# A change to a kernel

A Trainium2 kernel in Tile. Each change is traced through the code before it is run; then its result is given, and at the end why.

## The inputs

From the reference program:

~~~python
D_MODEL = 2048
BATCH = 1
SEQ = 512
DEPTH = 1
N_META = 16
BLOCK = 128
N_PAD = BLOCK - N_META
WINDOW = 128
ATT_HEADS = 16
ATT_KV_HEADS = 4
ATT_GROUP = ATT_HEADS // ATT_KV_HEADS
ATT_HEAD_DIM = D_MODEL // 32
ATT_WIDTH = ATT_HEADS * ATT_HEAD_DIM
ATT_KV_WIDTH = ATT_KV_HEADS * ATT_HEAD_DIM
ML_HEADS = 4
ML_V_DIM = D_MODEL // 8
ML_QK_DIM = ML_V_DIM // 2
ML_WIDTH = ML_HEADS * ML_V_DIM
ML_QK_WIDTH = ML_HEADS * ML_QK_DIM
CONV_WIDTH = 4
GATE_SOFTCAP = 15.0
IN_SIZES = (ATT_WIDTH, ATT_KV_WIDTH, ATT_KV_WIDTH,
            ML_QK_WIDTH, ML_QK_WIDTH, ML_WIDTH,
            ML_WIDTH, ML_HEADS, ML_HEADS)
IN_COLS = sum(IN_SIZES)
MIX_WIDTH = ATT_WIDTH + ML_WIDTH
D_FF = 4 * D_MODEL
N_BUCKETS = 32
MAX_DISTANCE = 128
EPS = 1e-6
NEG = -1e30
kernel_name = "hymba_swa_sink_mlstm_sqrelu"
_drawn_inputs = setup_inputs
def setup_inputs(seed: int = 0) -> dict:
    key = jax.random.key(seed)
    ks = jax.random.split(key, 16)
    f32 = jnp.float32
    nrm = lambda k, shape, s: jax.random.normal(k, shape, f32) * s
    return {
        "x": nrm(ks[0], (BATCH, SEQ, D_MODEL), 1.0),
        "meta_tokens": nrm(ks[1], (N_META, D_MODEL), 1.0),
        "w_in": nrm(ks[2], (DEPTH, D_MODEL, IN_COLS), D_MODEL ** -0.5),
        "conv_w": nrm(ks[3], (DEPTH, CONV_WIDTH, 2 * ML_QK_WIDTH), CONV_WIDTH ** -0.5),
        "conv_b": nrm(ks[4], (DEPTH, 2 * ML_QK_WIDTH), 0.01),
        "b_igate": nrm(ks[5], (DEPTH, ML_HEADS), 0.1),
        "b_fgate": jnp.linspace(3.0, 6.0, ML_HEADS, dtype=f32)[None] + nrm(ks[6], (DEPTH, ML_HEADS), 0.1),
        "attn_sinks": nrm(ks[7], (DEPTH, ATT_HEADS), 0.5),
        "rel_bias": nrm(ks[8], (N_BUCKETS, ATT_HEADS), 0.5),
        "mh_norm": 1.0 + nrm(ks[9], (DEPTH, ML_WIDTH), 0.02),
        "w_out": nrm(ks[10], (DEPTH, MIX_WIDTH, D_MODEL), MIX_WIDTH ** -0.5),
        "norm_mix": 1.0 + nrm(ks[11], (DEPTH, D_MODEL), 0.02),
        "norm_mlp": 1.0 + nrm(ks[12], (DEPTH, D_MODEL), 0.02),
        "w_up": nrm(ks[13], (DEPTH, D_MODEL, D_FF), D_MODEL ** -0.5),
        "w_down": nrm(ks[14], (DEPTH, D_FF, D_MODEL), D_FF ** -0.5),
        "norm_final": 1.0 + nrm(ks[15], (D_MODEL,), 0.02),
    }
def setup_inputs(seed=0):
    import zlib
    import numpy as np
    out = dict(_drawn_inputs(seed))
    spreads = {}
    factors = {'conv_b': 64.0,
     'b_igate': 25.133,
     'attn_sinks': 185.72,
     'mh_norm': 64.652,
     'norm_mix': 4.198,
     'norm_mlp': 10.885,
     'norm_final': 20.753}
    for name, (base, spread) in spreads.items():
        noise = np.random.default_rng([zlib.crc32(name.encode()), seed]).standard_normal(out[name].shape)
        drawn = base * np.exp(spread * noise) if base else spread * noise
        out[name] = __import__('jax').numpy.asarray(drawn.astype(out[name].dtype))
    for name, factor in factors.items():
        out[name] = (out[name] * factor).astype(out[name].dtype)
    return out
~~~

## The kernel

This version passes the check below. Parts that the changes do not touch are left out, as marked.

~~~python
import math
from contextlib import ExitStack
import numpy as np
import concourse.bass as bass
import concourse.tile as tile
from concourse import mybir
from concourse._compat import with_exitstack
F32 = mybir.dt.float32
F32R = mybir.dt.float32r
AF = mybir.ActivationFunctionType
ALU = mybir.AluOpType
PSUM = bass.MemoryType.PSUM
DRAM = bass.MemoryType.DRAM
P = 128
D = 2048
KT = D // P
SEQ = 512
NB = SEQ // P
META = 16
TOK = META + SEQ
HALF = TOK // 2
HEADS = 16
KV = 4
GRP = 4
HD = 64
MH = 4
MV = 256
FF = 8192
NBUCKET = 32
MAXDIST = 128
EPS = 1e-6
NEG = -1e30
NA0 = 4
WARM = 5
NQ = FF // P // 2
HTOK = SEQ // 2
NS_ = 3
MAN = {mybir.EngineType.PE}
ORDER = (0, 1, 3, 4, 6, 5, 2)
VL = 384
VM = 144
Q0, K0, V0, MQ0, MK0, MV0, MO0, G0 = 0, 1024, 1280, 1536, 2048, 2560, 3584, 4608
C_GMIX, C_GMLP, C_MH, C_CW, C_CB, C_SINK, C_GB, C_II = 0, 16, 32, 40, 72, 80, 96, 104
C_ID, C_TRI, C_MASK, C_ONE = 112, 240, 368, 496
C_N = 624
def q_columns():
    cols = []
    for ct in range(8):
        p, g = divmod(ct, GRP)
        for half in range(2):
            h = (2 * p + half) * GRP + g
            cols += list(range(h * HD, (h + 1) * HD))
    return np.array(cols)
def distance_onehot():
    exact = NBUCKET // 2
    d = np.arange(256)
    ratio = np.maximum(d, exact).astype(np.float32) / np.float32(exact)
    large = exact + (
        np.log(ratio) / np.float32(math.log(MAXDIST / exact)) * np.float32(NBUCKET - exact)
    ).astype(np.int32)
    bucket = np.where(d < exact, d, np.minimum(large, NBUCKET - 1))
    oh = np.zeros((P, VL + VM), np.float32)
    for i in range(VL):
        dist = i - 127
        oh[bucket[dist] if 0 <= dist < 128 else NBUCKET, i] = 1.0
    for i in range(VM):
        oh[bucket[i], VL + i] = 1.0
    return oh
@with_exitstack
def hybrid_layer(ctx, tc, io, out):
    nc = tc.nc
    pe, act, dve, pool, sync = nc.tensor, nc.scalar, nc.vector, nc.gpsimd, nc.sync
    cpool = ctx.enter_context(tc.tile_pool(name="cpool", bufs=1))
    wpool = ctx.enter_context(tc.tile_pool(name="wpool", bufs=3))
    xpool = ctx.enter_context(tc.tile_pool(name="xpool", bufs=1))
    gps = ctx.enter_context(tc.tile_pool(name="gps", bufs=4, space=PSUM))
    aps = ctx.enter_context(tc.tile_pool(name="aps", bufs=4, space=PSUM))
    dpool = ctx.enter_context(tc.tile_pool(name="dpool", bufs=1, space=DRAM))
    def bank(shape=(P, 512)):
        return gps.tile(list(shape), F32, tag="g", name="g")
    def abank(shape=(P, 512)):
        return aps.tile(list(shape), F32, tag="a", name="a")
    def xslot(i, shape):
        return xpool.tile(list(shape), F32R, tag=f"s{i}", name=f"s{i}")
    cst = cpool.tile([P, C_N], F32, name="cst")
# ... lines 86 to 93 left out
    mhalf = cpool.tile([P, 8], F32, name="mhalf")
    pool.memset(mhalf[:], -0.5)
    def split(dst_hi, dst_lo, src):
        act.copy(dst_hi, src)
        dve.tensor_tensor(out=dst_lo, in0=src, in1=dst_hi.bitcast(F32), op=ALU.subtract)
    def raw_tile():
        return wpool.tile([P, 2048], F32, tag="raw", name="raw", bufs=2)
    def hi_lo():
        hi = wpool.tile([P, 1024], F32R, tag="whi", name="whi")
        lo = wpool.tile([P, 1024], F32R, tag="wlo", name="wlo")
        return hi, lo
    def units(src):
        raw = raw_tile()
        sync.dma_start(out=raw[:], in_=src)
        for u in range(2):
            hi, lo = hi_lo()
            split(hi[:], lo[:], raw[:, u * 1024 : (u + 1) * 1024])
            yield hi, lo
    def rsqrt_mean(ssq, n, name, width, eps=None):
        v = cpool.tile([P, width], F32, name=name)
        if eps is None:
            pool.tensor_scalar(out=v[:], in0=ssq, scalar1=1.0 / n, scalar2=EPS, op0=ALU.mult, op1=ALU.add)
        else:
            pool.tensor_scalar(out=v[:], in0=ssq, scalar1=1.0 / n, scalar2=None, op0=ALU.mult)
            pool.tensor_tensor(out=v[:], in0=v[:], in1=eps, op=ALU.add)
        pool.tensor_tensor(out=v[:], in0=v[:], in1=mhalf[:, :width], op=ALU.pow)
        return v
    b1 = ExitStack()
    bpool = b1.enter_context(tc.tile_pool(name="bpool", bufs=1))
    qa = [bpool.tile([P, GRP, SEQ], F32, name=f"qa{p}") for p in range(2)]
    mq = bpool.tile([P, MH, SEQ], F32, name="mq")
    mk = bpool.tile([P, MH, TOK], F32, name="mk")
    rbc = bpool.tile([P, TOK], F32, name="rbc")
    xh, xl = [None] * KT, [None] * KT
    wtile = iter(range(64))
    def gemm_wide(bank=bank):
        ps = [bank((P, HALF)) for _ in range(2)]
        for u, (hi, lo) in enumerate(units(io["w1"][next(wtile)])):
# ... lines 132 to 141 left out
    def gemm_real():
        ps = bank()
        for u, (hi, lo) in enumerate(units(io["w1"][next(wtile)])):
            for j in range(8):
                kt = 8 * u + j
                wh, wl = hi[:, j * P : (j + 1) * P], lo[:, j * P : (j + 1) * P]
                xhr, xlr = xh[kt][:, META:], xl[kt][:, META:]
                pe.matmul(ps[:], wh, xhr, start=kt == 0, stop=False)
                pe.matmul(ps[:], wh, xlr, start=False, stop=False)
                pe.matmul(ps[:], wl, xhr, start=False, stop=kt == KT - 1)
        return ps
    groups = [(0, 1), (1, 1)] + [(k, 2) for k in range(2, KT, 2)]
    with tc.tile_pool(name="a0", bufs=1) as a0:
        ps0 = [bank() for _ in range(NA0)]
        warm = a0.tile([P, 256], F32, name="warm", tag="dg")
        dve.memset(warm[:], 0.0)
        act.copy(mhalf[:, :1], mhalf[:, 1:2])
        for _ in range(WARM):
            pe.matmul(ps0[0][:, :256], warm[:, :P], warm[:], start=True, stop=True)
        ssq = cpool.tile([P, NB + 1], F32, name="ssq")
        pool.memset(ssq[:], 1.0)
        def square_sums(b):
            n = P if b < NB else META
            xt = a0.tile([P, D], F32, name="xtok", bufs=2)
            sync.dma_start(out=xt[:n], in_=io["x"][b * P : (b + 1) * P] if b < NB else io["meta"])
            act.activation(xt[:n], xt[:n], AF.Square, accum_out=ssq[:n, b : b + 1])
        for k0, kn in groups:
            xr = a0.tile([P, kn, TOK], F32, name=f"xr{k0}")
# ... lines 170 to 200 left out
        dg = a0.tile([P, NB + 1, P], F32, name="dg", tag="dg")
# ... lines 202 to 210 left out
        rb = a0.tile([P, HEADS], F32, name="rb")
# ... lines 212 to 214 left out
        oh = a0.tile([P, VL + VM], F32, name="oh")
        sync.dma_start(out=oh[:], in_=io["oh"])
        vec = a0.tile([HEADS, VL + VM], F32, name="vec")
# ... lines 218 to 221 left out
        vdram = dpool.tile([HEADS, VL + VM], F32, name="vdram")
        sync.dma_start(out=vdram[:], in_=vec[:])
    def evac_q(ps, ct):
        p, g = divmod(ct, GRP)
        dve.scalar_tensor_tensor(
            out=qa[p][:, g], in0=ps[:], scalar=HD**-0.5, in1=rbc[:, META:], op0=ALU.mult, op1=ALU.mult
        )
    for ct in range(NA0):
        evac_q(ps0[ct], ct)
    def scale_rows(dst, ps):
        for s in range(2):
            sl = slice(s * HALF, (s + 1) * HALF)
            dve.tensor_tensor(out=dst[:, sl], in0=ps[s][:], in1=rbc[:, sl], op=ALU.mult)
    attn = ExitStack()
    apool = attn.enter_context(tc.tile_pool(name="apool", bufs=1, reuse_waits="tile"))
    vtok = apool.tile([P, NB, KV * HD], F32, name="vtok")
    vm = [apool.tile([P, KV * HD], F32, name=f"vm{i}") for i in range(2)]
    kz = {}
    def k_tile(p, ps):
        ks = apool.tile([P, TOK], F32, name="ks", tag="kv_t", bufs=1)
        scale_rows(ks, ps)
        for half in range(2):
            z = apool.tile([P, 832], F32, name=f"kz{p}{half}", tag=f"kz{half}", bufs=2)
# ... lines 245 to 252 left out
    def v_tile(p):
        ps = gemm_wide()
        vs = apool.tile([P, TOK], F32, name="vs", tag="kv_t", bufs=1)
        vx = apool.tile([P, 240], F32, name="vx", tag="pt", bufs=4)
# ... lines 257 to 269 left out
    def load_bias(p):
        b0 = apool.tile([P, 2 * GRP, 144], F32, name="b0")
        bb = apool.tile([P, 2 * GRP, 272], F32, name="bb")
        h0 = 2 * p * GRP
        W = VL + VM
        base = vdram[:]
        def win(off, pstep, n):
            return bass.AP(
                tensor=base.tensor, offset=base.offset + h0 * W + off,
                ap=[[pstep, P], [W, 2 * GRP], [1, n]],
            )
# ... lines 281 to 285 left out
    def attend(p, n):
# ... lines 287 to 290 left out
        for half in range(2):
            kv = 2 * p + half
            pr = apool.tile([P, GRP, width], F32, name="pr", tag="pr", bufs=2)
            st = apool.tile([P, 5, GRP], F32, name="st", tag="st", bufs=4)
# ... lines 295 to 324 left out
        for ci, (c0, v) in enumerate(chunks):
            pts = []
            for half in range(2):
# ... lines 328 to 330 left out
                pt = apool.tile([P, GRP * P], F32, name="pt", tag="pt", bufs=4)
# ... lines 332 to 343 left out
    def conv_tile(c):
        ps = gemm_wide()
        r = bpool.tile([P, TOK + 3], F32, name="cr", tag="cr", bufs=2)
        y = bpool.tile([P, TOK], F32, name="cy", tag="cy", bufs=1)
# ... lines 348 to 369 left out
    NS = NB + 1
    gt = {}
    def gate_tile():
        gr = bpool.tile([P, KT * 8], F32, name="gr")
        gw = bpool.tile([P, KT, 16], F32R, name="gw")
# ... lines 375 to 378 left out
        ps = [bank((P, HALF)) for _ in range(2)]
        for kt in range(KT):
# ... lines 381 to 386 left out
        g16 = bpool.tile([16, TOK], F32, name="g16", tag="cy", bufs=1)
# ... lines 388 to 390 left out
        tp = abank((P, NS, 8))
# ... lines 392 to 395 left out
        G = bpool.tile([P, NS, 8], F32, name="G")
# ... lines 397 to 404 left out
        def small(name):
            return bpool.tile([P, NS, MH], F32, name=name)
        li, lf, t1, t2, z, z2, acc = (small(f"gt{i}") for i in range(7))
# ... lines 408 to 431 left out
        b_, cb, wc, eb = (bpool.tile([P, NS * MH], F32, name=n) for n in ("gb_", "gcb", "gwc", "geb"))
# ... lines 433 to 439 left out
    def open_mlstm(mpool):
        ml["pool"] = mpool
        ml["v"] = mpool.tile([P, NB, MH, MV + 1], F32, name="mv1")
        ml["vm"] = mpool.tile([META, MH, MV + 1], F32, name="mvm")
        ml["C"] = mpool.tile([P, MH, MV + 1], F32, name="C")
        dve.memset(ml["v"][:, :, :, MV:], 1.0)
        dve.memset(ml["vm"][:, :, MV:], 1.0)
    def mv_tile(c):
        h, half = divmod(c, 2)
        ps = gemm_wide()
        vs = ml["pool"].tile([P, TOK], F32, name="mvs", bufs=1)
        scale_rows(vs, ps)
        t = abank((P, NB, P))
        for b in range(NB):
            pe.transpose(t[:, b], vs[:, META + b * P : META + (b + 1) * P], ident)
        act.copy(ml["v"][:, :, h, half * P : (half + 1) * P], t[:])
        t = abank((META, P))
        pe.transpose(t[:], vs[:, :META], ident)
        act.copy(ml["vm"][:, h, half * P : (half + 1) * P], t[:])
    def state_update(s):
# ... lines 460 to 464 left out
        kw = ml["pool"].tile([P, MH, P], F32, name="kw", bufs=1)
        v = ml["vm"] if s == 0 else ml["v"][:, s - 1]
        C = ml["C"]
# ... lines 468 to 480 left out
    def mlstm_block(n):
# ... lines 482 to 485 left out
        db = mp.tile([P, MH, P], F32, name="db", bufs=1)
# ... lines 487 to 493 left out
        e = mp.tile([P, MH, P], F32, name="e", bufs=1)
        qs = mp.tile([P, MH, P], F32, name="qs", bufs=1)
# ... lines 496 to 507 left out
        num = mp.tile([P, MH, MV + 1], F32, name="num", bufs=1)
        st = mp.tile([P, 3, MH], F32, name="mst", bufs=2)
        junk = mp.tile([P, MV], F32, name="mjunk", bufs=1)
# ... lines 511 to 542 left out
    def hm_raw(c):
        h, half = divmod(c, 2)
        return mk[:, h, META:] if half else mq[:, h]
    def mo_evac(c, ps):
        g = ml["pool"].tile([P, SEQ], F32, name=f"mo{c}")
        dve.tensor_tensor(out=g[:], in0=ps[:], in1=rbc[:, META:], op=ALU.mult)
        act.activation(g[:], g[:], AF.Sigmoid)
        return g
# ... lines 551 to 560 left out
    for c in range(8):
        conv_tile(c)
        if c < NB:
            attend(1, c)
    attn.close()
    mls = ExitStack()
    open_mlstm(mls.enter_context(tc.tile_pool(name="mpool", bufs=1, reuse_waits="tile")))
    for c in range(8):
# ... lines 569 to 571 left out
    for c in range(8):
        gates.append(mo_evac(c, gemm_real()))
        if c < NB:
            mlstm_block(c)
    ah, al = [None] * KT, [None] * KT
    for kt in range(KT):
        ah[kt], al[kt] = xslot(2 * kt, (P, SEQ)), xslot(2 * kt + 1, (P, SEQ))
        if kt < 8:
            src = qa[kt // GRP][:, kt % GRP]
        else:
            c = kt - 8
            src = gates[c][:]
            dve.scalar_tensor_tensor(
                out=src, in0=hm_raw(c), scalar=mhn[:, c : c + 1], in1=src, op0=ALU.mult, op1=ALU.mult
            )
        split(ah[kt][:], al[kt][:], src)
    mls.close()
    b1.close()
    NJ = 4
    KQ = KT // 2
    hdram = dpool.tile([NB, P, D], F32, name="hdram")
    fdram = [dpool.tile([P, 4 * HTOK], F32, name=f"fd{i}") for i in range(NQ)]
    ssh = cpool.tile([P, NB, NJ], F32, name="ssh")
    def square_sum(junk, b, j, src):
        act.activation(junk, src, AF.Square, accum_out=ssh[:, b, j : j + 1])
    def tok_gemm(ps, stat, hi, lo, kts, first, last):
        for j, kt in enumerate(kts):
            wh, wl = hi[:, j * 512 : (j + 1) * 512], lo[:, j * 512 : (j + 1) * 512]
            for b in range(NB):
                a, c = stat(kt, b)
                pe.matmul(ps[b][:], a, wh, start=kt == first, stop=False)
                pe.matmul(ps[b][:], a, wl, start=False, stop=False)
                pe.matmul(ps[b][:], c, wh, start=False, stop=kt == last)
    def mix_stat(kt, b):
        t = slice(b * P, (b + 1) * P)
        return ah[kt][:, t], al[kt][:, t]
    b2s = ExitStack()
    b2 = b2s.enter_context(tc.tile_pool(name="b2", bufs=1, reuse_waits="tile"))
    yh, yl = {}, {}
    for j in range(NJ):
        for p in range(7):
            if j < 2:
                yh[p, j] = b2.tile([P, 2, HTOK], F32R, name=f"yh{p}_{j}")
                yl[p, j] = b2.tile([P, 2, HTOK], F32R, name=f"yl{p}_{j}")
    def sum_tile():
        return b2.tile([P, 1024], F32, name="s", tag="s", bufs=NS_)
    NC = 8
    FK = FF // P // NC
    FQ = FK // 2
    fq = {}
    def f_parts(i, src):
        s0 = i % (FQ + 2) * 4
        fq[i] = [[xslot(s0 + 2 * h + n, (P, 2, HTOK)) for n in range(2)] for h in range(2)]
        src = src.rearrange("p (a b c) -> p a b c", a=2, b=2)
        for h, (a, a2) in enumerate(fq[i]):
            split(a[:], a2[:], src[:, h])
    def up_quad(quad):
        raws = []
        for i in range(2):
            if quad % 2:
                raw = b2b.tile([P, 2048], F32, name=f"raw{i}")
            else:
                raw = raw_tile()
            sync.dma_start(out=raw[:], in_=io["w3"][quad, i])
            raws.append(raw)
        x11, x12 = raws[0][:, :1024], raws[0][:, 1024:]
        x22, x21 = raws[1][:, :1024], raws[1][:, 1024:]
        s1, s2, s3, s4 = (sum_tile() for _ in range(4))
        nb = abank if quad % 2 else bank
        pa, pb, pc = (nb((P, 2, HTOK)) for _ in range(3))
        pd = nb((P, HTOK))
        def operand(src):
            w = hi_lo()
            split(w[0][:], w[1][:], src)
            return w
        def product(p, w, out, q0=0, q1=KQ):
            for q in range(q0, q1):
                wh, wl = (t[:, q * P : (q + 1) * P] for t in w)
                ah_, al_ = yh[p, q // 2][:, q % 2], yl[p, q // 2][:, q % 2]
                pe.matmul(out, wh, ah_, start=q == 0, stop=False)
                pe.matmul(out, wh, al_, start=False, stop=False)
                pe.matmul(out, wl, ah_, start=False, stop=q == KQ - 1)
        pp2, pp6 = pa[:, 1], pd[:]
        def w_sum(dst, in0, in1, op):
            dve.tensor_tensor(out=dst[:], in0=in0, in1=in1, op=op)
        if quad == 0:
            pp2, pp6 = pp6, pp2
            w_sum(s1, x21, x22, ALU.add)
            w_sum(s2, s1[:], x11, ALU.subtract)
            w_sum(s4, x12, s2[:], ALU.subtract)
            early = [(p, operand(src), o) for p, src, o in ((0, x11, pa[:, 0]), (1, x12, pp2), (2, s4[:], pc[:, 1]))]
            yield
            product(*early[0], 0, 2)
            yield
            for (p, w, o), q0 in zip(early, (2, 0, 0)):
                product(p, w, o, q0, KQ - 2)
            yield
            for p, w, o in early:
                product(p, w, o, KQ - 2, KQ)
            product(4, operand(s1[:]), pb[:, 1])
            product(3, operand(x22), pc[:, 0])
            w_sum(s3, x11, x21, ALU.subtract)
            product(6, operand(s3[:]), pb[:, 0])
            product(5, operand(s2[:]), pp6)
        else:
            product(0, operand(x11), pa[:, 0])
            product(1, operand(x12), pp2)
            product(3, operand(x22), pc[:, 0])
            w_sum(s1, x21, x22, ALU.add)
            w_sum(s2, s1[:], x11, ALU.subtract)
            product(4, operand(s1[:]), pb[:, 1])
            w_sum(s3, x11, x21, ALU.subtract)
            product(6, operand(s3[:]), pb[:, 0])
            w_sum(s4, x12, s2[:], ALU.subtract)
            product(5, operand(s2[:]), pp6)
            product(2, operand(s4[:]), pc[:, 1])
        if quad == NQ - 1:
            for i in range(0, FQ, 2):
                raw = raw_tile()
                for u in range(2):
                    part = raw[:, u * 1024 : (u + 1) * 1024]
                    sync.dma_start(out=part, in_=fdram[i + u][:])
                    f_parts(i + u, part)
        d = b2b.tile([P, 4, HTOK], F32, name="d", bufs=2)
        sb = b2b.tile([P, HTOK], F32, name="sb")
        u2 = b2b.tile([P, 1, HTOK], F32, name="u2")
        u = b2b.tile([P, 2, HTOK], F32, name="u")
        act.copy(sb[:], pa[:, 0])
        dve.tensor_tensor(out=d[:, 0], in0=sb[:], in1=pp2, op=ALU.add)
        dve.tensor_tensor(out=u2[:, 0], in0=sb[:], in1=pp6, op=ALU.add)
        dve.tensor_tensor(out=u[:], in0=u2[:].to_broadcast([P, 2, HTOK]), in1=pb[:], op=ALU.add)
        dve.tensor_tensor(out=d[:, 3], in0=u[:, 0], in1=pb[:, 1], op=ALU.add)
        dve.tensor_tensor(out=d[:, 1:3], in0=u[:], in1=pc[:], op=ALU.add)
        act.activation(d[:], d[:], AF.Relu)
        act.activation(d[:], d[:], AF.Square)
        act.dma_start(out=fdram[quad][:], in_=d[:].rearrange("p a b -> p (a b)"))
    first_quad = up_quad(0)
    with tc.tile_pool(name="b2a", bufs=1, reuse_waits="tile") as b2a:
        for j in range(NJ):
            cols = slice(j * 512, (j + 1) * 512)
            ps = [bank() for _ in range(NB)]
            hs = []
            for r in range(4):
                for u, (hi, lo) in enumerate(units(io["w2"][j, r])):
                    k0 = 4 * r + 2 * u
                    tok_gemm(ps, mix_stat, hi, lo, (k0, k0 + 1), 0, KT - 1)
                hs.append(b2a.tile([P, 512], F32, name=f"hs{r}", bufs=2))
                sync.dma_start(out=hs[r][:], in_=io["x"][r * P : (r + 1) * P, cols])
                if j > 0:
                    pool.tensor_scalar(
                        out=hs[r][:], in0=hs[r][:], scalar1=sc[:, r : r + 1], scalar2=1.0, op0=ALU.mult, op1=ALU.mult
                    )
            y = b2a.tile([P, 4, SEQ], F32, name="y")
            if j == 0:
                for b in range(NB):
                    dve.tensor_tensor(out=hs[b][:], in0=ps[b][:], in1=hs[b][:], op=ALU.add)
                    square_sum(y[:, 3], b, j, hs[b][:])
                sc = rsqrt_mean(ssh[:, :, 0], 512, "sc", NB)
                for b in range(NB):
                    dve.tensor_scalar(
                        out=hs[b][:], in0=hs[b][:], scalar1=sc[:, b : b + 1], scalar2=None, op0=ALU.mult
                    )
                epss = cpool.tile([P, NB], F32, name="epss")
                pool.tensor_tensor(out=epss[:], in0=sc[:], in1=sc[:], op=ALU.mult)
                pool.tensor_tensor(out=ssh[:, :, 0], in0=ssh[:, :, 0], in1=epss[:], op=ALU.mult)
                pool.tensor_scalar(out=epss[:], in0=epss[:], scalar1=EPS, scalar2=None, op0=ALU.mult)
            else:
                for b in range(NB):
                    dve.scalar_tensor_tensor(
                        out=hs[b][:], in0=ps[b][:], scalar=sc[:, b : b + 1], in1=hs[b][:], op0=ALU.mult, op1=ALU.add
                    )
            for b in range(NB):
                sync.dma_start(out=hdram[b, :, cols], in_=hs[b][:])
            ts = [abank((P, NB, P)) for _ in range(4)]
            def transposes(i, bs):
                for b in bs:
                    pe.transpose(ts[i][:, b], hs[b][:, i * P : (i + 1) * P], ident)
            if j == NJ - 1:
                with tc.manual_schedule(engines=MAN):
                    next(first_quad)
                    for i in range(4):
                        transposes(i, (0, 1))
                    next(first_quad)
                    for i in range(4):
                        transposes(i, (2, 3))
                    next(first_quad)
            else:
                for i in range(4):
                    transposes(i, range(NB))
            for i in range(4):
                kt = 4 * j + i
                src = ts[i][:].rearrange("p a b -> p (a b)")
                act.activation(y[:, i], src, AF.Copy, scale=gmlp[:, kt : kt + 1])
            if j >= 2:
                for i, p in enumerate(ORDER):
                    yh[p, j] = xslot(4 * i + 2 * (j - 2), (P, 2, HTOK))
                    yl[p, j] = xslot(4 * i + 2 * (j - 2) + 1, (P, 2, HTOK))
            y11, y12 = y[:, 0:2, :HTOK], y[:, 0:2, HTOK:]
            y21, y22 = y[:, 2:4, :HTOK], y[:, 2:4, HTOK:]
            t1, t2, t4 = (b2a.tile([P, 2, HTOK], F32, name=f"t{i}")[:] for i in range(3))
            t3 = y12
            split(yh[0, j][:], yl[0, j][:], y11)
            split(yh[1, j][:], yl[1, j][:], y21)
            split(yh[2, j][:], yl[2, j][:], y22)
            dve.tensor_tensor(out=t1, in0=y12, in1=y11, op=ALU.subtract)
            dve.tensor_tensor(out=t2, in0=y22, in1=t1, op=ALU.subtract)
            dve.tensor_tensor(out=t4, in0=y21, in1=t2, op=ALU.subtract)
            dve.tensor_tensor(out=t3, in0=y22, in1=y12, op=ALU.subtract)
            for p, src in ((4, t1), (3, t4), (6, t3), (5, t2)):
                split(yh[p, j][:], yl[p, j][:], src)
            if j > 0:
                for b in range(NB):
                    square_sum(y[:, 3], b, j, hs[b][:])
    ss2 = cpool.tile([P, NB], F32, name="ss2")
    dve.tensor_reduce(out=ss2[:], in_=ssh[:], op=ALU.add, axis=mybir.AxisListType.X)
    rstd2 = rsqrt_mean(ss2[:], D, "rstd2", NB, epss[:])
    r2 = cpool.tile([P, NB], F32, name="r2")
    pool.tensor_tensor(out=r2[:], in0=rstd2[:], in1=rstd2[:], op=ALU.mult)
    pool.tensor_tensor(out=r2[:], in0=r2[:], in1=sc[:], op=ALU.mult)
    with tc.tile_pool(name="b2b", bufs=1, reuse_waits="tile") as b2b:
        for _ in first_quad:
            pass
        for quad in range(1, NQ):
            for _ in up_quad(quad):
                pass
    b2s.close()
    b3 = ctx.enter_context(tc.tile_pool(name="b3", bufs=1, reuse_waits="tile"))
    h1 = [None] * NB
    nf = None
    def add_mlp(ps, b, cols):
        dve.scalar_tensor_tensor(
            out=h1[b][:, cols], in0=ps[:], scalar=r2[:, b : b + 1], in1=h1[b][:, cols],
            op0=ALU.mult, op1=ALU.add,
        )
    for c in range(NC):
        for i in range(c * FQ, (c + 1) * FQ):
            if c > 0:
                fr = b3.tile([P, 4 * HTOK], F32, name="fr", bufs=2)
                sync.dma_start(out=fr[:], in_=fdram[i][:])
                f_parts(i, fr[:])
        def f_stat(kt, b):
            t = slice(b % 2 * P, b % 2 * P + P)
            a, a2 = fq[c * FQ + kt // 2][b // 2]
            return a[:, kt % 2, t], a2[:, kt % 2, t]
        if c == 0:
            for b in range(NB):
                h1[b] = b3.tile([P, D], F32, name=f"h1_{b}")
            nf = b3.tile([P, D], F32, name="nf")
            junk = b3.tile([P, 512], F32, name="junk")
        last = c == NC - 1
        for j in range(NJ):
            if last and j == NJ - 1:
                break
            cols = slice(j * 512, (j + 1) * 512)
            ps = [(abank if j % 2 else bank)() for _ in range(NB)]
            for r in range(2):
                for u, (hi, lo) in enumerate(units(io["w4"][c, j, r])):
                    k0 = 4 * r + 2 * u
                    tok_gemm(ps, f_stat, hi, lo, (k0, k0 + 1), 0, FK - 1)
            for b in range(NB):
                if c == 0:
                    sync.dma_start(out=h1[b][:, cols], in_=hdram[b, :, cols])
                add_mlp(ps[b], b, cols)
                if last:
                    square_sum(junk[:], b, j, h1[b][:, cols])
                    dve.tensor_tensor(out=h1[b][:, cols], in0=h1[b][:, cols], in1=nf[:, cols], op=ALU.mult)
        if c == 1:
            sync.dma_start(out=nf[:], in_=io["nf"])
    cols = slice(3 * 512, D)
    wh, wl = [], []
    for r in range(2):
        raw = raw_tile()
        sync.dma_start(out=raw[:], in_=io["w4"][NC - 1, 3, r])
        for j in range(4):
            kt = 4 * r + j
            wh.append(b3.tile([P, 512], F32R, name=f"lh{kt}"))
            wl.append(b3.tile([P, 512], F32R, name=f"ll{kt}"))
            split(wh[kt][:], wl[kt][:], raw[:, j * 512 : (j + 1) * 512])
    for b in range(NB):
        ps = bank()
        tok = slice(b * P, (b + 1) * P)
        for kt in range(FK):
            a, a2 = f_stat(kt, b)
            pe.matmul(ps[:], a, wh[kt][:], start=kt == 0, stop=False)
            pe.matmul(ps[:], a, wl[kt][:], start=False, stop=False)
            pe.matmul(ps[:], a2, wh[kt][:], start=False, stop=kt == FK - 1)
        add_mlp(ps, b, cols)
        square_sum(junk[:], b, 3, h1[b][:, cols])
        s1 = b3.tile([P, 1], F32, name=f"s1_{b}")
        dve.tensor_reduce(out=s1[:], in_=ssh[:, b], op=ALU.add, axis=mybir.AxisListType.X)
        r = rsqrt_mean(s1[:], D, f"rf{b}", 1, epss[:, b : b + 1])
        cut = 768
        act.activation(h1[b][:, :cut], h1[b][:, :cut], AF.Copy, scale=r[:])
        act.dma_start(out=out[tok, :cut], in_=h1[b][:, :cut])
        dve.tensor_scalar(
            out=h1[b][:, cut:1536], in0=h1[b][:, cut:1536], scalar1=r[:], scalar2=None, op0=ALU.mult
        )
        sync.dma_start(out=out[tok, cut:1536], in_=h1[b][:, cut:1536])
        dve.scalar_tensor_tensor(
            out=h1[b][:, cols], in0=h1[b][:, cols], scalar=r[:], in1=nf[:, cols], op0=ALU.mult, op1=ALU.mult
        )
        sync.dma_start(out=out[tok, cols], in_=h1[b][:, cols])
def layouts(inputs):
    a = {k: np.asarray(v) for k, v in inputs.items()}
    f32 = np.float32
    x = a["x"][0]
    w_in = a["w_in"][0]
    xt = np.concatenate([a["meta_tokens"], x], axis=0).T.reshape(KT, P, TOK).transpose(1, 0, 2)
    cols = q_columns()
    def kslab(w):
        return w.reshape(KT, P, -1).transpose(1, 0, 2)
    wa = kslab(w_in[:, Q0 + cols[: NA0 * P]])
    order = [(K0, 0), (V0, 0), (K0, 1), (V0, 1)]
    tiles = [w_in[:, s + i * P : s + (i + 1) * P] for s, i in order]
    tiles += [w_in[:, Q0 + cols[ct * P : (ct + 1) * P]] for ct in range(NA0, 8)]
    tiles += [w_in[:, MQ0 + i * P : MQ0 + (i + 1) * P] for i in range(8)]
    tiles += [w_in[:, MV0 + i * P : MV0 + (i + 1) * P] for i in range(8)]
    tiles += [w_in[:, MO0 + i * P : MO0 + (i + 1) * P] for i in range(8)]
    w1 = np.stack([kslab(t).reshape(P, 2048) for t in tiles])
    wg = kslab(w_in[:, G0 : G0 + 8]).reshape(P, KT * 8)
    w_out = a["w_out"][0]
    w_out = np.concatenate([w_out[cols], w_out[1024:]], axis=0)
    w2 = w_out.reshape(4, 4, P, 4, 512).transpose(3, 0, 2, 1, 4).reshape(4, 4, P, 2048)
    w3 = a["w_up"][0].reshape(4, 2, 2, P, NQ, 2, P)
    w3 = [[w3[:, kh, :, :, :, i].transpose(3, 2, 0, 1, 4).reshape(NQ, P, 1024) for kh in range(2)] for i in range(2)]
    w3 = np.stack(
        [np.concatenate([w3[0][0], w3[0][1]], axis=2), np.concatenate([w3[1][1], w3[1][0]], axis=2)], axis=1
    )
    w4 = a["w_down"][0].reshape(8, 2, 4, P, 4, 512).transpose(0, 4, 1, 3, 2, 5).reshape(8, 4, 2, P, 2048)
    cst = np.zeros((P, C_N), f32)
    s = np.arange(P)
    cst[:, C_ID : C_ID + P] = np.eye(P, dtype=f32)
    causal = s[:, None] <= s[None, :]
    cst[:, C_TRI : C_TRI + P] = causal
    cst[:, C_MASK : C_MASK + P] = np.where(causal, f32(0.0), f32(NEG))
    cst[:, C_ONE : C_ONE + P] = 1.0
    cst[:16, C_II : C_II + 8] = np.concatenate([np.eye(8, dtype=f32)] * 2)
    cst[:, C_GMIX : C_GMIX + KT] = a["norm_mix"][0].reshape(KT, P).T
    cst[:, C_GMLP : C_GMLP + KT] = a["norm_mlp"][0].reshape(KT, P).T
    cst[:, C_MH : C_MH + 8] = a["mh_norm"][0].reshape(8, P).T
    cst[:, C_CW : C_CW + 32] = a["conv_w"][0].reshape(4, 8, P).transpose(2, 1, 0).reshape(P, 32)
    cst[:, C_CB : C_CB + 8] = a["conv_b"][0].reshape(8, P).T
    cst[:, C_SINK : C_SINK + HEADS] = a["attn_sinks"][0][None]
    cst[:, C_GB : C_GB + 4] = a["b_igate"][0][None]
    cst[:, C_GB + 4 : C_GB + 8] = a["b_fgate"][0][None]
    nf = np.broadcast_to(a["norm_final"][None], (P, D))
    arrays = dict(
        x=x, meta=a["meta_tokens"], xt=xt, wa=wa, w1=w1, wg=wg, w2=w2, w3=w3, w4=w4,
        cst=cst, nf=nf, rel_bias=a["rel_bias"], oh=distance_onehot(),
    )
    return {k: np.ascontiguousarray(v) for k, v in arrays.items()}
def kernel(**inputs):
    import concourse.bacc as _bacc
    from concourse.bass_utils import run_bass_kernel_spmd as _run
    nc = _bacc.Bacc("TRN2", target_bir_lowering=False, num_devices=1)
    arrays, io = {}, {}
    for name, v in layouts(inputs).items():
        arrays[f"in_{name}_dram"] = v
        io[name] = nc.dram_tensor(
            f"in_{name}_dram", v.shape, mybir.dt.from_np(v.dtype), kind="ExternalInput"
        ).ap()
    out = nc.dram_tensor("out_0_dram", (SEQ, D), F32, kind="ExternalOutput").ap()
    with tile.TileContext(nc, schedule_with_timeline_sim=True) as tc:
        hybrid_layer(tc, io, out)
    r = _run(nc, [arrays], core_ids=[0])
    return r.results[0]["out_0_dram"].reshape(1, SEQ, D)
~~~

## The check

Each version is built for the chip and then run in the instruction-level simulator with its race detector on. The run must end, and the outputs must be finite and agree with the reference within bounds. A version can fail by a data race, a semaphore race, a deadlock, NaN or inf, wrong values, a read of memory that it has not written, or a refusal by the build. The simulator fills memory that was never written with NaN and refuses most reads of bytes that still belong to an earlier tile. Tile gives a tile its slot at its first write; tiles of one tag take their slots in the order in which the code first writes them, while other ready work may be reordered; a deadlock over slots is found when the kernel is built.

## Change 1, to the kernel above

~~~diff
--- before.py
+++ after.py
@@ -589,7 +589,7 @@
     b1.close()
     NJ = 4
     KQ = KT // 2
-    hdram = dpool.tile([NB, P, D], F32, name="hdram")
+    hd = [[dpool.tile([P, 512], F32, name=f"hd{j}_{b}") for b in range(NB)] for j in range(NJ)]
     fdram = [dpool.tile([P, 4 * HTOK], F32, name=f"fd{i}") for i in range(NQ)]
     ssh = cpool.tile([P, NB, NJ], F32, name="ssh")
     def square_sum(junk, b, j, src):
@@ -608,23 +608,18 @@
     b2s = ExitStack()
     b2 = b2s.enter_context(tc.tile_pool(name="b2", bufs=1, reuse_waits="tile"))
     yh, yl = {}, {}
-    for j in range(NJ):
-        for p in range(7):
-            if j < 2:
-                yh[p, j] = b2.tile([P, 2, HTOK], F32R, name=f"yh{p}_{j}")
-                yl[p, j] = b2.tile([P, 2, HTOK], F32R, name=f"yl{p}_{j}")
+    for p in ORDER:
+        for j in range(2):
+            yh[p, j] = b2.tile([P, 2, HTOK], F32R, name=f"yh{p}_{j}")
+            yl[p, j] = b2.tile([P, 2, HTOK], F32R, name=f"yl{p}_{j}")
     def sum_tile():
         return b2.tile([P, 1024], F32, name="s", tag="s", bufs=NS_)
-    NC = 8
-    FK = FF // P // NC
-    FQ = FK // 2
-    fq = {}
-    def f_parts(i, src):
-        s0 = i % (FQ + 2) * 4
-        fq[i] = [[xslot(s0 + 2 * h + n, (P, 2, HTOK)) for n in range(2)] for h in range(2)]
-        src = src.rearrange("p (a b c) -> p a b c", a=2, b=2)
-        for h, (a, a2) in enumerate(fq[i]):
-            split(a[:], a2[:], src[:, h])
+    def operand(src):
+        w = hi_lo()
+        split(w[0][:], w[1][:], src)
+        return w
+    def w_sum(dst, in0, in1, op):
+        dve.tensor_tensor(out=dst[:], in0=in0, in1=in1, op=op)
     def up_quad(quad):
         raws = []
         for i in range(2):
@@ -640,10 +635,6 @@
         nb = abank if quad % 2 else bank
         pa, pb, pc = (nb((P, 2, HTOK)) for _ in range(3))
         pd = nb((P, HTOK))
-        def operand(src):
-            w = hi_lo()
-            split(w[0][:], w[1][:], src)
-            return w
         def product(p, w, out, q0=0, q1=KQ):
             for q in range(q0, q1):
                 wh, wl = (t[:, q * P : (q + 1) * P] for t in w)
@@ -652,8 +643,6 @@
                 pe.matmul(out, wh, al_, start=False, stop=False)
                 pe.matmul(out, wl, ah_, start=False, stop=q == KQ - 1)
         pp2, pp6 = pa[:, 1], pd[:]
-        def w_sum(dst, in0, in1, op):
-            dve.tensor_tensor(out=dst[:], in0=in0, in1=in1, op=op)
         if quad == 0:
             pp2, pp6 = pp6, pp2
             w_sum(s1, x21, x22, ALU.add)
@@ -685,13 +674,6 @@
             w_sum(s4, x12, s2[:], ALU.subtract)
             product(5, operand(s2[:]), pp6)
             product(2, operand(s4[:]), pc[:, 1])
-        if quad == NQ - 1:
-            for i in range(0, FQ, 2):
-                raw = raw_tile()
-                for u in range(2):
-                    part = raw[:, u * 1024 : (u + 1) * 1024]
-                    sync.dma_start(out=part, in_=fdram[i + u][:])
-                    f_parts(i + u, part)
         d = b2b.tile([P, 4, HTOK], F32, name="d", bufs=2)
         sb = b2b.tile([P, HTOK], F32, name="sb")
         u2 = b2b.tile([P, 1, HTOK], F32, name="u2")
@@ -741,7 +723,7 @@
                         out=hs[b][:], in0=ps[b][:], scalar=sc[:, b : b + 1], in1=hs[b][:], op0=ALU.mult, op1=ALU.add
                     )
             for b in range(NB):
-                sync.dma_start(out=hdram[b, :, cols], in_=hs[b][:])
+                sync.dma_start(out=hd[j][b][:], in_=hs[b][:])
             ts = [abank((P, NB, P)) for _ in range(4)]
             def transposes(i, bs):
                 for b in bs:
@@ -795,69 +777,191 @@
             for _ in up_quad(quad):
                 pass
     b2s.close()
-    b3 = ctx.enter_context(tc.tile_pool(name="b3", bufs=1, reuse_waits="tile"))
-    h1 = [None] * NB
-    nf = None
-    def add_mlp(ps, b, cols):
+    NC = 8
+    FK = FF // P // NC
+    FQ = FK // 2
+    RING = 24
+    PLAIN = (0, 1, 7, 3)
+    RELEASE = (7, 0, 1, 2, 4, 5, 6, 3)
+    b3s = ExitStack()
+    b3 = b3s.enter_context(tc.tile_pool(name="b3", bufs=1, reuse_waits="tile"))
+    tp = b3
+    banks = iter(range(1 << 20))
+    unit, slots = {}, {}
+    def gbank(shape=(P, 512)):
+        return (bank, abank)[next(banks) // 4 % 2](shape)
+    def ring_unit(key, slot):
+        slots[key] = slot
+        shape = (P, 2, HTOK)
+        if slot < KT:
+            unit[key] = [xslot(2 * slot + n, shape) for n in range(2)]
+        else:
+            unit[key] = [b3.tile(list(shape), F32R, name=f"r{slot}_{n}") for n in range(2)]
+        return unit[key]
+    def form_slots(c, pair):
+        order = PLAIN + (4, 5, 2, 6)
+        if c == 0:
+            free = range(KT, RING) if pair else (14, 15, 0, 1, 2, 3, 4, 5)
+        elif pair == 0:
+            free = [slots[c - 2, 1, f] for f in RELEASE] if c > 1 else range(6, 14)
+        else:
+            free = [slots[c - 1, 0, f] for f in RELEASE]
+        return dict(zip(order, free))
+    frs, fslots = {}, {}
+    def f_load(c, pair):
+        fr = frs[c, pair] = b3.tile([P, 2, 4, HTOK], F32, name="fr", bufs=2)
+        for u in range(2):
+            sync.dma_start(
+                out=fr[:, u].rearrange("p a b -> p (a b)"), in_=fdram[c * FQ + 2 * pair + u][:]
+            )
+        fslots[c, pair] = form_slots(c, pair)
+    def f_unit(c, pair, f, src):
+        hi, lo = ring_unit((c, pair, f), fslots[c, pair][f])
+        split(hi[:], lo[:], src)
+    def f_plain(c, pair):
+        for f, i in zip(PLAIN, range(4)):
+            f_unit(c, pair, f, frs[c, pair][:, :, i])
+    def f_sums(c, pair):
+        a11, a12, a21, a22 = (frs[c, pair][:, :, i] for i in range(4))
+        s1, s2 = (b3.tile([P, 2, HTOK], F32, name=f"fs{i}")[:] for i in range(2))
+        dve.tensor_tensor(out=s1, in0=a21, in1=a22, op=ALU.add)
+        dve.tensor_tensor(out=s2, in0=s1, in1=a11, op=ALU.subtract)
+        dve.tensor_tensor(out=a12, in0=a12, in1=s2, op=ALU.subtract)
+        dve.tensor_tensor(out=a21, in0=a11, in1=a21, op=ALU.subtract)
+        for f, src in ((4, s1), (5, s2), (2, a12), (6, a21)):
+            f_unit(c, pair, f, src)
+    raws_ = iter(range(1 << 20))
+    def raw3(src):
+        raw = raw_tile() if next(raws_) % 3 < 2 else tp.tile([P, 2048], F32, name="raw3")
+        sync.dma_start(out=raw[:], in_=src)
+        return raw
+    def add_block(c, j, d):
+        for b in range(NB):
+            act.activation(d[:, b], d[:, b], AF.Copy, scale=r2[:, b : b + 1])
+            pool.dma_start(out=hd[j][b][:], in_=d[:, b], accum_op=ALU.add)
+    def f_stat(c, kt, b):
+        t = slice(b % 2 * P, b % 2 * P + P)
+        q = kt // 2
+        hi, lo = unit[c, q // 2, ((0, 1), (7, 3))[b // 2][kt % 2]]
+        return hi[:, q % 2, t], lo[:, q % 2, t]
+    def down_classic(c, j, done):
+        def stat(kt, b):
+            return f_stat(c, kt, b)
+        ps = [gbank() for _ in range(NB)]
+        for r in range(2):
+            raw = raw3(io["w4c"][c, j - 2, r])
+            for u in range(2):
+                hi, lo = operand(raw[:, u * 1024 : (u + 1) * 1024])
+                k0 = 4 * r + 2 * u
+                tok_gemm(ps, stat, hi, lo, (k0, k0 + 1), 0, FK - 1)
+        done(c, j, ps)
+    def classic_done(c, j, ps):
+        d = tp.tile([P, NB, 512], F32, name="d", bufs=2)
+        for b in range(NB):
+            act.activation(d[:, b], ps[b][:], AF.Copy, scale=r2[:, b : b + 1])
+            pool.dma_start(out=hd[j][b][:], in_=d[:, b], accum_op=ALU.add)
+    def down_seven(c, j, done):
+        raws = [raw3(io["w4w"][c, j, i]) for i in range(2)]
+        y11, y21 = raws[0][:, :1024], raws[0][:, 1024:]
+        y22, y12 = raws[1][:, :1024], raws[1][:, 1024:]
+        t1, t2, t3, t4 = (tp.tile([P, 1024], F32, name="s", tag="s", bufs=NS_) for _ in range(4))
+        ps = {}
+        def product(p, w):
+            ps[p] = gbank((P, 2, HTOK))
+            wh, wl = w
+            for t in range(2):
+                for q in range(FQ):
+                    hi, lo = unit[c, q // 2, p]
+                    cols = slice(q * HTOK, (q + 1) * HTOK)
+                    a, a2 = (x[:, q % 2, t * P : (t + 1) * P] for x in (hi, lo))
+                    pe.matmul(ps[p][:, t], a, wh[:, cols], start=q == 0, stop=False)
+                    pe.matmul(ps[p][:, t], a, wl[:, cols], start=False, stop=False)
+                    pe.matmul(ps[p][:, t], a2, wh[:, cols], start=False, stop=q == FQ - 1)
+        product(0, operand(y11))
+        product(1, operand(y21))
+        product(2, operand(y22))
+        w_sum(t1, y12, y11, ALU.subtract)
+        w_sum(t2, y22, t1[:], ALU.subtract)
+        product(4, operand(t1[:]))
+        w_sum(t3, y22, y12, ALU.subtract)
+        product(5, operand(t2[:]))
+        w_sum(t4, y21, t2[:], ALU.subtract)
+        product(6, operand(t3[:]))
+        product(3, operand(t4[:]))
+        d = tp.tile([P, NB, 512], F32, name="d", bufs=2)
+        sb = tp.tile([P, 2, HTOK], F32, name="sb")
+        u0, u1 = (tp.tile([P, 2, HTOK], F32, name=f"u{i}") for i in range(2))
+        act.copy(sb[:], ps[0][:])
+        def c_out(row, col):
+            return d[:, 2 * row : 2 * row + 2, col * HTOK : (col + 1) * HTOK]
+        dve.tensor_tensor(out=c_out(0, 0), in0=sb[:], in1=ps[1][:], op=ALU.add)
+        dve.tensor_tensor(out=u1[:], in0=sb[:], in1=ps[5][:], op=ALU.add)
+        dve.tensor_tensor(out=u0[:], in0=u1[:], in1=ps[6][:], op=ALU.add)
+        dve.tensor_tensor(out=u1[:], in0=u1[:], in1=ps[4][:], op=ALU.add)
+        dve.tensor_tensor(out=c_out(0, 1), in0=u1[:], in1=ps[2][:], op=ALU.add)
+        dve.tensor_tensor(out=c_out(1, 1), in0=u0[:], in1=ps[4][:], op=ALU.add)
+        dve.tensor_tensor(out=c_out(1, 0), in0=u0[:], in1=ps[3][:], op=ALU.add)
+        done(c, j, d)
+    for pair in range(2):
+        f_load(0, pair)
+        f_plain(0, pair)
+    for pair in range(2):
+        f_sums(0, pair)
+    for c in range(NC - 1):
+        down_classic(c, 3, classic_done)
+        f_load(c + 1, 0)
+        f_plain(c + 1, 0)
+        down_seven(c, 0, add_block)
+        f_sums(c + 1, 0)
+        down_seven(c, 1, add_block)
+        f_load(c + 1, 1)
+        down_seven(c, 2, add_block)
+        f_plain(c + 1, 1)
+        f_sums(c + 1, 1)
+    b3s.close()
+    b4 = tp = ctx.enter_context(tc.tile_pool(name="b4", bufs=1, reuse_waits="tile"))
+    c = NC - 1
+    h1 = [b4.tile([P, D], F32, name=f"h1_{b}") for b in range(NB)]
+    for j in range(NJ):
+        for b in range(NB):
+            sync.dma_start(out=h1[b][:, j * 512 : (j + 1) * 512], in_=hd[j][b][:])
+    nf = b4.tile([P, D], F32, name="nf")
+    junk = b4.tile([P, 512], F32, name="junk")
+    sync.dma_start(out=nf[:], in_=io["nf"])
+    def add_mlp(src, b, cols):
         dve.scalar_tensor_tensor(
-            out=h1[b][:, cols], in0=ps[:], scalar=r2[:, b : b + 1], in1=h1[b][:, cols],
-            op0=ALU.mult, op1=ALU.add,
+            out=h1[b][:, cols], in0=src, scalar=r2[:, b : b + 1], in1=h1[b][:, cols], op0=ALU.mult, op1=ALU.add
         )
-    for c in range(NC):
-        for i in range(c * FQ, (c + 1) * FQ):
-            if c > 0:
-                fr = b3.tile([P, 4 * HTOK], F32, name="fr", bufs=2)
-                sync.dma_start(out=fr[:], in_=fdram[i][:])
-                f_parts(i, fr[:])
-        def f_stat(kt, b):
-            t = slice(b % 2 * P, b % 2 * P + P)
-            a, a2 = fq[c * FQ + kt // 2][b // 2]
-            return a[:, kt % 2, t], a2[:, kt % 2, t]
-        if c == 0:
-            for b in range(NB):
-                h1[b] = b3.tile([P, D], F32, name=f"h1_{b}")
-            nf = b3.tile([P, D], F32, name="nf")
-            junk = b3.tile([P, 512], F32, name="junk")
-        last = c == NC - 1
-        for j in range(NJ):
-            if last and j == NJ - 1:
-                break
-            cols = slice(j * 512, (j + 1) * 512)
-            ps = [(abank if j % 2 else bank)() for _ in range(NB)]
-            for r in range(2):
-                for u, (hi, lo) in enumerate(units(io["w4"][c, j, r])):
-                    k0 = 4 * r + 2 * u
-                    tok_gemm(ps, f_stat, hi, lo, (k0, k0 + 1), 0, FK - 1)
-            for b in range(NB):
-                if c == 0:
-                    sync.dma_start(out=h1[b][:, cols], in_=hdram[b, :, cols])
-                add_mlp(ps[b], b, cols)
-                if last:
-                    square_sum(junk[:], b, j, h1[b][:, cols])
-                    dve.tensor_tensor(out=h1[b][:, cols], in0=h1[b][:, cols], in1=nf[:, cols], op=ALU.mult)
-        if c == 1:
-            sync.dma_start(out=nf[:], in_=io["nf"])
+    def last_done(c, j, blk):
+        cols = slice(j * 512, (j + 1) * 512)
+        for b in range(NB):
+            add_mlp(blk[b][:] if j == 2 else blk[:, b], b, cols)
+            square_sum(junk[:], b, j, h1[b][:, cols])
+            dve.tensor_tensor(out=h1[b][:, cols], in0=h1[b][:, cols], in1=nf[:, cols], op=ALU.mult)
+    down_seven(c, 0, last_done)
+    down_seven(c, 1, last_done)
+    down_classic(c, 2, last_done)
     cols = slice(3 * 512, D)
     wh, wl = [], []
+    free = [slots[c, pair, f] for pair in range(2) for f in (2, 4, 5, 6)]
     for r in range(2):
-        raw = raw_tile()
-        sync.dma_start(out=raw[:], in_=io["w4"][NC - 1, 3, r])
+        raw = raw3(io["w4c"][c, 1, r])
         for j in range(4):
             kt = 4 * r + j
-            wh.append(b3.tile([P, 512], F32R, name=f"lh{kt}"))
-            wl.append(b3.tile([P, 512], F32R, name=f"ll{kt}"))
+            wh.append(xslot(2 * free[kt], (P, 512)))
+            wl.append(xslot(2 * free[kt] + 1, (P, 512)))
             split(wh[kt][:], wl[kt][:], raw[:, j * 512 : (j + 1) * 512])
     for b in range(NB):
-        ps = bank()
+        ps = gbank()
         tok = slice(b * P, (b + 1) * P)
         for kt in range(FK):
-            a, a2 = f_stat(kt, b)
+            a, a2 = f_stat(c, kt, b)
             pe.matmul(ps[:], a, wh[kt][:], start=kt == 0, stop=False)
             pe.matmul(ps[:], a, wl[kt][:], start=False, stop=False)
             pe.matmul(ps[:], a2, wh[kt][:], start=False, stop=kt == FK - 1)
-        add_mlp(ps, b, cols)
+        add_mlp(ps[:], b, cols)
         square_sum(junk[:], b, 3, h1[b][:, cols])
-        s1 = b3.tile([P, 1], F32, name=f"s1_{b}")
+        s1 = b4.tile([P, 1], F32, name=f"s1_{b}")
         dve.tensor_reduce(out=s1[:], in_=ssh[:, b], op=ALU.add, axis=mybir.AxisListType.X)
         r = rsqrt_mean(s1[:], D, f"rf{b}", 1, epss[:, b : b + 1])
         cut = 768
@@ -898,6 +1002,13 @@
         [np.concatenate([w3[0][0], w3[0][1]], axis=2), np.concatenate([w3[1][1], w3[1][0]], axis=2)], axis=1
     )
     w4 = a["w_down"][0].reshape(8, 2, 4, P, 4, 512).transpose(0, 4, 1, 3, 2, 5).reshape(8, 4, 2, P, 2048)
+    w4c = w4[:, 2:]
+    w4q = a["w_down"][0].reshape(8, 4, 2, P, 4, 2, 256)[:, :, :, :, :3]
+    w4q = w4q.transpose(0, 4, 2, 5, 3, 1, 6).reshape(8, 3, 2, 2, P, 1024)
+    w4w = np.stack(
+        [np.concatenate([w4q[:, :, 0, 0], w4q[:, :, 1, 0]], axis=3), np.concatenate([w4q[:, :, 1, 1], w4q[:, :, 0, 1]], axis=3)],
+        axis=2,
+    )
     cst = np.zeros((P, C_N), f32)
     s = np.arange(P)
     cst[:, C_ID : C_ID + P] = np.eye(P, dtype=f32)
@@ -916,7 +1027,7 @@
     cst[:, C_GB + 4 : C_GB + 8] = a["b_fgate"][0][None]
     nf = np.broadcast_to(a["norm_final"][None], (P, D))
     arrays = dict(
-        x=x, meta=a["meta_tokens"], xt=xt, wa=wa, w1=w1, wg=wg, w2=w2, w3=w3, w4=w4,
+        x=x, meta=a["meta_tokens"], xt=xt, wa=wa, w1=w1, wg=wg, w2=w2, w3=w3, w4c=w4c, w4w=w4w,
         cst=cst, nf=nf, rel_bias=a["rel_bias"], oh=distance_onehot(),
     )
     return {k: np.ascontiguousarray(v) for k, v in arrays.items()}
~~~

### Trace

1. The diff, in order.
 - `hdram` becomes sixteen DRAM tiles `hd[j][b]`, each `[P,512]`.
 - `yh`/`yl` are created in `ORDER`; names and shapes stay.
 - `operand` and `w_sum` move outward; `f_parts` and the prefetch in the last up quad go.
 - The phase-b stores go to `hd[j][b]`.
 - The down phase is new: pool `b3` (`r16..r23`, `fr`, `fs`, `raw3`, `d`, `s`, `sb`, `u`), ring slots on tags `s0..s31`, `gbank` over tags `g` and `a`, accumulating DMAs on the gpsimd queue, then pool `b4`.
 - `w4` becomes `w4c` and `w4w`.

2. Layout of the stored features. `w3` reshapes columns as `(NQ, 2, P)`, so a quad holds feature tiles kt and kt+1. The old code read `fq[..][b // 2]` and `[:, kt % 2]`, so d index 0..3 is (token half, kt parity). The new `frs[..][:, :, i]` gives a11, a12, a21, a22 for i=0..3. `PLAIN` gives forms 0=a11, 1=a12, 7=a21, 3=a22. `f_stat` picks `((0,1),(7,3))[b//2][kt%2]`, with pair q//2 and plane q%2. For kt=5, b=2: q=2, pair 1, plane 0, form 3 = a22. Correct.

3. Weights. `w4q` transposes to (c, j, parity, n half, P, q, 256). `w4w[...,0]` is B11|B21 and `[...,1]` is B22|B12, shape (8,3,2,P,2048). `down_seven` unpacks exactly these, and `cols = q*256..` walks the four quads. `w4c = w4[:, 2:]` is indexed by `j - 2`: 1 for j=3, 0 for j=2, and 1 in the tail. Correct.

4. Does the seven-product form give the product? Forms: f4=a21+a22, f5=f4-a11, f2=a12-f5, f6=a11-a21. T: t1=B12-B11, t2=B22-t1, t3=B22-B12, t4=B21-t2.
 - C11 = p0+p1.
 - u1 = p0+p5; u0 = u1+p6; u1 += p4.
 - C12 = u1+p2; C22 = u0+p4; C21 = u0+p3.
 These are Winograd's sums, with the sign of t4 absorbed in the plus. Each DVE op has one PSUM input, as the Trainium skill's PSUM page requires (two would read zeros); `sb` carries the other.
 `f_sums` overwrites a12 and a21 in place. Forms 1 and 7 read them in `f_plain`, issued earlier for the same pair each time; a21's sum reads itself before overwriting. No stale value.

5. Do the ring slots come free, and where is the last chunk? By hand:
 - (0,0): {14,15,0..5}; (0,1): {16..23}.
 - (1,0): {6..13}; (1,1) from (0,0): {14,15,0..5}.
 - (2,0) from (0,1): {16..23}; (2,1) from (1,0): {6..13}.
 - (3,0): {14,15,0..5}; (3,1): {16..23}. (4,0): {6..13}; (4,1): {14,15,0..5}.
 The period is 3, so (7,0)={6..13} and (7,1)={14,15,0..5}: all below `KT`, in `xpool`. Closing `b3` before chunk 7 thus strands no operand; the `r` tiles hold chunk 6 pair 1, last read in `down_seven(6, 2)`.
 Pair 0 of c+1 takes slots of (c-1,1), whose readers end with chunk c-1. Pair 1 takes (c,0), written by `f_plain(c+1, 1)` after `down_seven(c, 2)`. Every new first write follows the readers it waits for in the code, so no cycle forms.
 At chunk 0, slots 14 and 15 are tags s28..s31, beyond the largest `yh` index 4*6+3=27; slots 0..5 wait for the last quad's products, already issued.

6. The tail: `free` lists forms 2,4,5,6 of chunk 7, eight distinct slots. Their last readers are the products of `down_seven(7, 1)`. `down_classic(7, 2)` and the final loop use forms 0,1,7,3 only, so `xslot(2 * free[kt])` overwrites nothing live.

7. Banks. `gbank` alternates four `g`, four `a`; call n has a free bank of its tag once call n-8 and the calls before it are evacuated. The largest group has seven tiles, so n-8 belongs to an earlier group whose evacuation precedes in the code. First seven: calls 4..10 are a,a,a,a,g,g,g; the next: 11 g, 12..15 a, 16,17 g. No deadlock. Two chains share a bank: t=0 finishes its q loop before t=1 starts, and `first_mm` clears bits, not data, so the finished half stands.

8. Rotations. `s` has three buffers for four tiles: t4 reuses t1's, whose readers (`w_sum(t2`, `operand(t1)`) precede it. `fr` has two: the load of (c+1,0) follows `f_sums(c,0)`; that of (c+1,1) follows `f_sums(c,1)`. `raw3` rotates over two raw tiles and one pool tile, at most two live. After 7*8=56 calls, 56%3=2 makes the first call under `b4` allocate in `b4`, since `tp` was rebound.

9. Space. `b3`: 32 (r) +16 (fr) +4 (fs) +8 (raw3) +16 (d) +12 (s) +2 (sb) +4 (u) = 94 KiB. The previous `b2` with `b2b` is 56+12+16+8+1+1+2 = 96 KiB, and with `b2a` 98 KiB, over the same resident pools. `b4`: 32+8+2+8+16+12+2+4 = 84 KiB plus crumbs. Both fit below what already exists.

10. Is the accumulation into `hd` ordered? Phase b's `sync.dma_start(out=hd[j][b][:]...)` writes all sixteen tiles first. Then each chunk 0..6 issues `pool.dma_start(out=hd[j][b][:], in_=d[:, b], accum_op=ALU.add)`. The Trainium skill's DMA page puts accumulate on GpSimd only, which holds here, and warns that nothing but the earlier DMA's semaphore protects an accumulate from another access to the same bytes. Every such access names the same tile in full, so the tile's write-after-write edge carries a completion wait; successive additions to one tile are a chunk apart. The load into `h1` reads after the seventh addition. `d` is fp32 on both sides, no cast; its buffer is held until the DMA completes.

11. Scaling. Blocks of chunks 0..6 are multiplied by `r2[:, b:b+1]` on ScalarE before adding; chunk 7 applies `r2` in `add_mlp`. `hd` holds h times `sc`, and `r2 = rstd2^2*sc`, the old rule. Each j gets all eight chunks once. `square_sum` precedes the `nf` multiplication, and `ssh` was reduced into `ss2` earlier.

12. Indices: `fdram` reaches 7*4+2+1=31 of 32. Left-out lines (xh allocation, `gate_tile`'s own `tp`) do not decide anything: `gate_tile` assigns its `tp` locally.

13. Weighing: no fault followed from the code. The riskiest new access is the accumulate onto DRAM, closed by `out=hd[j][b][:]` naming a whole tracked tile; next is chunk 7's operands surviving `b3s.close()`, closed by `if slot < KT`. The forecast is a pass, with residual doubt over the accumulating DMA's ordering.

Verdict before the run: it passes the check (chance of passing: 85 in 100).

### Result

The version passed the check.

## Why change 1 passed

A near version was refused by the build:

~~~text
ValueError: Not enough space for pool "b4" with 116.125 kb per partition, max_allocated=0 in MemoryType.SB. There was 98.96875 kb per partition left
  Pool allocated at kernel.py:922
  line 1046, in kernel: hybrid_layer(tc, io, out)
~~~

From that version to this one:

~~~diff
--- before.py
+++ after.py
@@ -870,8 +870,8 @@
             ps[p] = gbank((P, 2, HTOK))
             wh, wl = w
-            for q in range(FQ):
-                hi, lo = unit[c, q // 2, p]
-                cols = slice(q * HTOK, (q + 1) * HTOK)
-                for t in range(2):
+            for t in range(2):
+                for q in range(FQ):
+                    hi, lo = unit[c, q // 2, p]
+                    cols = slice(q * HTOK, (q + 1) * HTOK)
                     a, a2 = (x[:, q % 2, t * P : (t + 1) * P] for x in (hi, lo))
                     pe.matmul(ps[p][:, t], a, wh[:, cols], start=q == 0, stop=False)
@@ -944,11 +944,11 @@
     cols = slice(3 * 512, D)
     wh, wl = [], []
+    free = [slots[c, pair, f] for pair in range(2) for f in (2, 4, 5, 6)]
     for r in range(2):
-        raw = raw_tile()
-        sync.dma_start(out=raw[:], in_=io["w4c"][c, 1, r])
+        raw = raw3(io["w4c"][c, 1, r])
         for j in range(4):
             kt = 4 * r + j
-            wh.append(b4.tile([P, 512], F32R, name=f"lh{kt}"))
-            wl.append(b4.tile([P, 512], F32R, name=f"ll{kt}"))
+            wh.append(xslot(2 * free[kt], (P, 512)))
+            wl.append(xslot(2 * free[kt] + 1, (P, 512)))
             split(wh[kt][:], wl[kt][:], raw[:, j * 512 : (j + 1) * 512])
     for b in range(NB):
~~~

The easiest place to break is the room for `b4`, which holds all of `h1`, `nf` and the working tiles of `down_seven` at once. Its tiles here add up as `h1` 32, `nf` 8, `junk` 2, `raw3` 8, `d` 16, `s` 12, `sb` 2 and `u0`/`u1` 4 KiB: 84 KiB. The four `s1_` tiles add 0.125 KiB if each takes 32 bytes.

The message reports 116.125 KiB wanted and 98.96875 KiB left. The near version had sixteen further `b4` tiles, `lh{kt}` and `ll{kt}`, each 512 fp32 words or 2 KiB: 32 KiB. Subtracting them gives 84.125 KiB, which leaves 14.84375 KiB spare.

The line that keeps `b4` within that room is `wh.append(xslot(2 * free[kt], (P, 512)))` with its `wl` twin; the new loop order in the first hunk changes no tile and so no pool size. They put the weights on existing `xpool` tags, whose ring tiles are also 2 KiB each. `free` names forms 2, 4, 5 and 6 of chunk 7, last read in `down_seven(c, 1, last_done)`; later products read only forms 0, 1, 7 and 3. All those slots lie below `KT`, so `b3s.close()` leaves them alone. The rule, that a pool must fit what is left per partition, comes from the message.

The trace in hindsight. Steps 6, 7 and 9 decided it: the sum of 84 KiB for `b4` "plus crumbs" agrees with 116.125 less 32 KiB, the eight reused slots are dead by then, and t=0 finishes its q loop before t=1 starts. The recount confirms 94 KiB for `b3`, 96 and 98 KiB for the earlier pools, 56 calls of `raw3` before `b4`, chunk 7 on slots 6 to 13 and 14, 15, 0 to 5, and 31 as the last `fdram` index. No step rested on a left-out line. The result settles, in the simulator, step 13's doubt over the order of accumulates into `hd`; on a chip that is not run.

To carry over. When a change adds a pool that holds a whole output beside its working tiles, add up its tiles against the space left. Where operands move onto existing slots instead, check that the tile sizes match and that the old tiles' last readers come earlier.
